# A change to a kernel

A Trainium2 kernel in raw Bass. Each change is traced through the code before it is run; then its result is given, and at the end why.

## The inputs

From the reference program:

~~~python
D_MODEL = 1024
BATCH = 1
SEQ = 512
DEPTH = 1
HEAD_DIM = 64
FOX_HEADS = 8
NSA_HEADS = 8
NSA_KV_HEADS = 2
CMP_BLOCK = 32
CMP_STRIDE = 16
CMP_HIDDEN = 256
SLC_BLOCK = 64
SLC_TOPK = 16
WINDOW = 512
Q_BLOCK = 128
N_GROUPS = 4
EXPERTS_PER_GROUP = 4
N_EXPERTS = N_GROUPS * EXPERTS_PER_GROUP
TOP_K_IN_GROUP = 2
D_EXPERT = 512
RMS_EPS = 1e-6
NEG_INF = -1e30
FORCE_SCORE = 1e4
FOX_W = FOX_HEADS * HEAD_DIM
NSA_W = NSA_HEADS * HEAD_DIM
NSA_KV_W = NSA_KV_HEADS * HEAD_DIM
IN_COLS = (FOX_W, FOX_W, FOX_W, FOX_HEADS,
           NSA_W, NSA_KV_W, NSA_KV_W, NSA_KV_W, NSA_KV_W, NSA_KV_W, NSA_KV_W, 3 * NSA_HEADS,
           D_MODEL, D_MODEL)
D_IN = sum(IN_COLS)
GRID_W = 64
EPS = 1e-6
NEG_INF_2 = -1e30
NA_HEADS = 8
NA_HEAD_DIM = 64
NA_WIN_H = 8
NA_WIN_W = 16
NA_QBLOCK_W = 16
NA_BAND_W = NA_QBLOCK_W + NA_WIN_W
NA_WIDTH = NA_HEADS * NA_HEAD_DIM
MLA_HEADS = 8
MLA_QK_NOPE = 64
MLA_QK_ROPE = 32
MLA_V_DIM = 64
MLA_Q_LORA = 256
MLA_KV_LORA = 128
MLA_QBLOCK = 128
def setup_inputs(seed=0):
    out = dict(first_inputs(seed))
    for name, value in second_inputs(seed + 1).items():
        if name != "x":
            out[name + "_2"] = value
    return out
def setup_inputs(seed=0):
    import zlib
    import numpy as np
    out = dict(_drawn_inputs(seed))
    spreads = {}
    factors = {'fox_q_g': 8.0,
     'fox_k_g': 4.316,
     'nsa_q_g': 8.0,
     'nsa_k_g': 7.517,
     'cmp_k_pos': 2.889,
     'b_group': 2.86,
     'b_router': 8.0,
     'mla_q_norm_g_2': 2.893,
     'ffn2_post_g_2': 3.368}
    for name, (base, spread) in spreads.items():
        noise = np.random.default_rng([zlib.crc32(name.encode()), seed]).standard_normal(out[name].shape)
        drawn = base * np.exp(spread * noise) if base else spread * noise
        out[name] = __import__('jax').numpy.asarray(drawn.astype(out[name].dtype))
    for name, factor in factors.items():
        out[name] = (out[name] * factor).astype(out[name].dtype)
    return out
~~~

## The kernel

This version passes the check below. Parts that the changes do not touch are left out, as marked.

~~~python
import numpy as np
P = 128
T, D = 512, 1024
NT = T // P
KD = D // P
H, DH = 8, 64
NE, NG, EPG, FE = 16, 4, 4, 512
NSLOT_BLOCKS = (2 * T + NE * (P - 1)) // P
F = 2816
NF = F // P
NCMP = 31
NEG = -1e30
STATIC = NE - 1
LAG = 2
CONSTS = {}
def _place(name, width):
    CONSTS[name] = (sum(w for _, w in CONSTS.values()), width)
for _name, _width in (("ident", P), ("flip", P), ("ones_upper", 896), ("dist", T), ("diag_mask", P),
                      ("cmp_dist", NT * NCMP), ("cmp_valid", 1), ("tri16", 256), ("iota_block", 8), ("slot_of", 16), ("over_of", 16),
# ... lines 20 to 25 stand in the diff
    tab = {}
    tab["ident"] = np.eye(P)
    tab["flip"] = np.eye(P)[::-1]
    tab["ones_upper"] = (p <= np.arange(896)[None] - 384)
    off = np.arange(T)[None] - 384 - p
# ... lines 31 to 46 left out
        tab[name] = fn(ang).astype(f).reshape(NT, P, 16).transpose(1, 0, 2).reshape(P, -1)
    masks = []
    for c0, band in ((0, 0), (16, 8), (48, 32)):
        col = c0 + np.arange(16)
        start = np.clip(col - 8, 0, 48)
        key = band + np.arange(32)
        ok = (key[None] >= start[:, None]) & (key[None] < start[:, None] + 16)
# ... lines 54 to 60 stand in the diff
    units, through = [], []
    own = [0]
    def unit(pieces, sem=None, value=None):
        if len(pieces) == 1:
            at, width, src = pieces[0]
# ... lines 66 to 115 left out
AT_COMPRESS, AT_MIX, AT_OUT, AT_FFN1 = 12, 16, 28, 32
# ... lines 117 to 120 left out
RAW = 2
JOBS = ([("ga", j) for j in range(8)] + [("fu", j) for j in range(8)] + [("gb", j) for j in range(8)]
# ... lines 123 to 125 left out
def fill_plan():
    items = [x for job in JOBS[:24] for x in job_items(job)]
    plan, at = [], 0
# ... lines 129 to 136 left out
def build_blocks(nc, w, out):
# ... lines 138 to 140 left out
    ALU, ACT, AX = mybir.AluOpType, mybir.ActivationFunctionType, mybir.AxisListType
    ds = bass.ds
    def sb(name, shape, dt=f32):
        return nc.alloc_sbuf_tensor(name, shape, dt)
    def view(ap, dims, off=0):
        return bass.AP(tensor=ap.tensor, offset=ap.offset + off, ap=[ap.ap[0]] + dims)
    const = sb("const", [P, NCONST])
# ... lines 148 to 150 left out
    isml = sb("isml", [P, 64], i32)
    sums = sb("sums", [P, 8])
    nmax = sb("nmax", [P, 8])
# ... lines 154 to 158 left out
    X_AT, H_AT, G_AT, RAW_AT, HT_AT, A_AT = 0, 4096, 8192, 10240, 22528, 30720
    LO_AT, HI_AT, AR = RAW_AT + 4096, RAW_AT + 8192, 17808
    areas = []
    for name, at, end in (("xarea", X_AT, H_AT), ("harea", H_AT, G_AT), ("garea", G_AT, RAW_AT), ("warea", RAW_AT, HT_AT),
                          ("tarea", HT_AT, A_AT), ("arena", A_AT, A_AT + AR)):
# ... lines 164 to 179 left out
    def whole(at, *shape):
        return area(at, shape, 0)
    def part(at, *shape):
        return area(at, shape, 1)
    def carve(at, *shape):
        return whole(A_AT + at, *shape)
    arena = areas[-1][2]
    xres, hn, gain = whole(X_AT, NT, D), whole(H_AT, NT, D), whole(G_AT, 2, D)
# ... lines 188 to 192 left out
    def c_(name):
        at, width = CONSTS[name]
        return const[:, at:at + width]
    ident, flip, upper, dist, diag_mask = (c_(n) for n in ("ident", "flip", "ones_upper", "dist", "diag_mask"))
    one_col = upper[:, 895:896]
    qT, kT, vf = carve(0, 4, T), carve(2048, 4, T), carve(4096, NT, 512)
    nqT, kkT = carve(6144, 4, T), carve(8192, 4, T)
# ... lines 200 to 206 stand in the diff
    blk_hi = [part(A_AT + 13440 + 1024 * k, 16, 62) for k in range(2)]
    blk_lo = [part(A_AT + 15488 + 1024 * k, 16, 62) for k in range(2)]
    hid = whole(X_AT + 2048, 2, 256)[0:62]
    hidc = whole(X_AT + 2560, 2, 2, 62)
    kcn = whole(X_AT + 2816, 2 * P)[0:NCMP]
    kcs, kcs_sq = whole(X_AT + 3072, P)[0:NCMP], whole(X_AT + 3200, P)[0:NCMP]
    PT = whole(H_AT, 2, 4, T)
    PB, tab, cumT = whole(X_AT, 4, T), whole(X_AT + 2048, 4, T), carve(13440 + 3 * T, T)
# ... lines 215 to 220 left out
    gates = small[:, 72:168]
    gcol = small[:, 168:172]
    posT = small[:, 172:204]
# ... lines 224 to 230 stand in the diff
    hid_hi, hid_lo = part(A_AT, HALF, T), part(A_AT + HALF * T, HALF, T)
    sgb = carve(2 * HALF * T, 2, T)
    qT2, kT2, Vband = carve(0, 4, T), carve(2048, 4, T), carve(4096, 4, 1024)
    v2, PB2 = carve(8192, NT, 512), carve(8192, 4, T)
    xrev = carve(10240, H, 384)
# ... lines 236 to 241 left out
    qTm, kTm, vm = carve(0, H, T), carve(4096, H, T), carve(8192, NT, 512)
    cT_hi, cT_lo = part(HT_AT + 4 * T, 3, T), part(HT_AT + KD * T + 4 * T, 3, T)
    PBm, zero_tab = carve(10240, 4, T), carve(12288, T)
    qz, kf = carve(12800, NT, 768), whole(H_AT, NT, 768)
    ropes = whole(H_AT + 3072, 4, 256)
# ... lines 247 to 257 stand in the diff
        blk_ready blk_high blk_low cmp_psum gelu_done hidt_psum hidc_ready cmp2_psum kcn_ready kcn_psum kct_ready
# ... lines 259 to 266 stand in the diff
    s = {n: nc.alloc_semaphore(n) for n in names}
    units, through = weight_units(w)
    moe_in = [s[f"moe{i}"] for i in range(12)]
    raw_in = [s[f"raw{i}"] for i in range(RAW)]
    def moe_unit(b, i):
        if isinstance(b, int):
            count = 6 if b else 4
            if i >= count:
                b, i = b + 1, i - count
            n = 6 * b - 2 + i if b else i
            if b < STATIC:
                return n, n % 12, n // 12 + 1
        elif i >= 6:
            b, i = b + 1, i - 6
        return 6 * b - 2 + i, 6 + i, b - 7
    def moe_high(b, i):
# ... lines 283 to 285 left out
        if not (isinstance(n, int) and n < 2):
            act.wait_ge(s["moe_done"], n - 1)
        act.activation(w_hi[:, parity, :], moe_raw[slot], ACT.Copy).then_inc(s["moe_hi"], 1)
    def moe_low(b, i):
        dve, parity = nc.vector, i % 2
        n, slot, _ = moe_unit(b, i)
        dve.wait_ge(s["moe_hi"], n + 1)
        dve.tensor_tensor(w_lo[:, parity, :], moe_raw[slot], w_hi[:, parity, :].bitcast(f32), ALU.subtract)\
            .then_inc(s["moe_lo"], 1)
    def unit_through(eng, u, i=0):
        sem, value = through[u]
        eng.wait_ge(s[sem], i + value)
    def split_high(u, i=0):
        act = nc.scalar
        act.wait_ge(raw_in[u % RAW], 32 * (u // RAW + 1) + (i * 16))
        if u >= 2:
            unit_through(act, u - 2, i)
        act.activation(w_hi[:, u % 2, :], raw[:, u % RAW, :], ACT.Copy).then_inc(s["split_hi"], 1)
# ... lines 304 to 316 left out
    def make_phase(name):
# ... lines 318 to 322 left out
        for pair in range(len(heads) // 2):
            kind = heads[2 * pair][0]
# ... lines 325 to 328 left out
            for br in branches:
# ... lines 330 to 333 left out
                for i in range(NT):
                    for e_, h in enumerate(both):
# ... lines 336 to 338 left out
                        if kind in ("fox", "nsa") and br != "cmp":
# ... lines 340 to 342 left out
                            st.update(lhsT=q_of[:, P * i:P * i + P], rhs=k_of[:, 0:n], keys=n, mask=kind == "fox",
                                      blocks=[(P * j, P) for j in range(i + 1)])
# ... lines 345 to 347 left out
                        elif br == "cmp":
                            st.update(lhsT=half(nqT, h)[:, h // 2, P * i:P * i + P], rhs=half(kcT, h)[:, kv, :], keys=NCMP,
                                      blocks=[(0, NCMP)], rows=NCMP, table=c_("cmp_dist"), shift=NCMP * i,
# ... lines 351 to 357 left out
                        else:
                            st.update(lhsT=qTm[0:96, h, P * i:P * i + P], rhs=kTm[0:96, h, :], keys=T, table=zero_tab,
                                      blocks=[(P * j, P) for j in range(NT)])
# ... lines 361 to 381 left out
        return dict(name=name, units=units, steps=steps, groups=groups, pb={"first": PB, "na": PB2, "mla": PBm}[name],
                    tab={"first": [tab[:, k, :] for k in range(4)], "na": tab2, "mla": None}[name], n_pairs=len(heads) // 2)
# ... lines 384 to 386 left out
        ph.update(n0=n_steps, u0=n_units, p0=n_pairs)
# ... lines 388 to 402 left out
    def attend_pe(pe, ph, table=None, fill=None):
        steps, units, n0, u0 = ph["steps"], ph["units"], ph["n0"], ph["u0"]
# ... lines 405 to 451 left out
    def attend_dve(dve, ph, evac, table=None, fill=None):
        steps, n0 = ph["steps"], ph["n0"]
# ... lines 454 to 488 left out
    def attend_act(act, ph, evac, table=None, fill=None, split=None):
        steps, n0, u0 = ph["steps"], ph["n0"], ph["u0"]
# ... lines 491 to 494 left out
        for d in range(rounds + LAG):
# ... lines 496 to 500 left out
            for m in range(2 * (d - LAG), 2 * (d - LAG) + 2):
                if 0 <= m:
                    st = steps[m]
                    u = u0 + st["u"]
                    act.wait_ge(s["pt_psum"], n0 + m + 1)
# ... lines 506 to 511 left out
            for m in range(2 * d, 2 * d + 2):
                if m < len(steps):
                    st = steps[m]
                    act.wait_ge(s["scored"], n0 + m + 1)
                    if n0 + m >= 8:
                        act.wait_ge(s["recd"], n0 + m - 7)
                    k = (n0 + m) % 8
                    p = ph["pb"][:, (n0 + m) % 4, 0:st["keys"]]
                    nc.scalar.activation(p, p, ACT.Exp, bias=nmax[:, k:k + 1], scale=-1.0,
                                         accum_out=sums[:, k:k + 1]).then_inc(s["expd"], 1)
# ... lines 522 to 526 left out
    def attend_pool(pool, ph):
        steps, n0 = ph["steps"], ph["n0"]
        for m, st in enumerate(steps):
            pool.wait_ge(s["recd"], n0 + m + 1)
# ... lines 531 to 538 left out
    def fill_unit(job):
        kind, j = job
        per, at = {"ga": (2, AT_MIX), "fu": (4, AT_MIX + 4), "gb": (2, AT_MIX + 6), "nu": (4, AT_MIX + 10)}[kind]
        return at + j // per
    def fill_bank(job):
        kind, j = job
# ... lines 545 to 549 left out
    assert ENDS[("ga", 4)] > 4 * NT + LAG - 1
    def free_tab(eng, ph, g):
        if g >= 4:
            eng.wait_ge(s["scored"], ph["n0"] + ph["groups"][g - 4]["end"])
# ... lines 554 to 560 stand in the diff
        def _(sp):
            def piece(u, at, src):
                k, cols = src.shape[1], src.shape[2]
                return raw[:, u % RAW, at:at + k * cols].rearrange("p (c n) -> p c n", c=k)
            def feed(u):
                if u >= RAW:
                    sp.wait_ge(s["split_lo"], u - RAW + 1)
                for at, width, src in units[u]:
                    k, cols = src.shape[1], src.shape[2]
                    if width == 288 and cols == 8:
                        dst = raw[:, u % RAW, 0:k * width].rearrange("p (c n) -> p c n", c=k)[:, :, at:at + cols]
                    else:
                        dst = raw[:, u % RAW, at:at + k * width].rearrange("p (c n) -> p c n", c=k)[:, :, 0:cols]
# ... lines 574 to 590 stand in the diff
            for u in range(AT_OUT + 2, AT_FFN1):
                feed(u)
            def expert_unit(b, i, e):
                n, slot, _ = moe_unit(b, i)
                name, h = (("w_gate", i) if i < 2 else ("w_up", i - 2) if i < 4 else ("w_down", i - 4))
                if isinstance(n, int) and n >= 12 and b < STATIC:
                    sp.wait_ge(s["moe_lo"], n - 11)
                elif not isinstance(n, int):
                    sp.wait_ge(s["moe_lo"], n - 5)
# ... lines 600 to 606 left out
            for i in range(4):
                if i == 0:
                    sp.wait_ge(s["pv_psum"], len(first["units"]))
                if i == 3:
                    sp.wait_ge(s["mixed"], 16)
                expert_unit(0, i, 0)
            for b in range(1, STATIC):
                for i in range(6):
                    n = moe_unit(b, i)[0]
# ... lines 616 to 629 stand in the diff
                    expert_unit(b, i, e)
                before = expert(b - 1)
                for i in range(4, 6):
                    expert_unit(b, i, before)
            final = expert(last)
            for i in range(2):
                n, slot, _ = moe_unit(last + 1, i)
                sp.wait_ge(s["moe_lo"], 6 * last + i)
# ... lines 638 to 644 stand in the diff
                    sp.wait_ge(s["split_lo"], i + (u - RAW + 1))
                    for k in range(2):
# ... lines 647 to 652 stand in the diff
                        gate_up_unit(3 + q, 4 * i)
# ... lines 654 to 660 stand in the diff
            ffn_half(0, "ffn2", AT_FFN2)
            ffn_half(1, "ffn2", AT_FFN2)
            for t in range(NT):
                sp.wait_ge(s["res_ready"], 4 * 4 + t + 1)
                sp.dma_start(out[0, t * P:(t + 1) * P, :], xres[:, t, :]).then_inc(s["out_dma"], 16)
            sp.wait_ge(s["out_dma"], 16 * NT)
        @block.gpsimd
        def _(pool):
            steps_done = counter()
            def chained(ins):
                steps_done[0] += 1
                ins.then_inc(s["pool_step"], 1)
                pool.wait_ge(s["pool_step"], steps_done[0])
            gains = ["norm_mix_g", "norm_ffn_g", "ffn1_pre_g_2", "ffn1_post_g_2", "mix_pre_g_2", "mix_post_g_2",
                     "ffn2_pre_g_2", "ffn2_post_g_2"]
            def load_gain(k):
                if k >= 2:
                    pool.wait_ge(s["gain_used"], k - 1)
# ... lines 679 to 685 stand in the diff
            for k, name in enumerate(("cmp_k_pos", "cmp_v_pos")):
                pool.dma_start(pos_raw[16 * k:16 * k + 16, :], w[name][0].rearrange("(c two) d -> c (two d)", two=2))\
                    .then_inc(s["pos_in"], 16)
            pool.dma_start(forget, w["b_forget"].partition_broadcast(P)[:, 0, :]).then_inc(s["misc_in"], 16)
            pool.dma_start(small[:, 526:526 + 4], w["b_group"].partition_broadcast(P)[:, 0, :]).then_inc(s["misc_in"], 16)
            pool.dma_start(small[:, 530:530 + 16], w["b_router"].partition_broadcast(P)[:, 0, :]).then_inc(s["misc_in"], 16)
            for k, name in enumerate(("cmp_k_w2", "cmp_v_w2")):
                pool.dma_start(cmp_w2[:, k, :, :], w[name][0].rearrange("(c p) d -> p c d", p=P)).then_inc(s["misc_in"], 16)
            pool.dma_start(small[:, 600:856], w["mla_q_norm_g_2"].partition_broadcast(P)[:, 0, :]).then_inc(s["misc_in"], 16)
            pool.dma_start(small[:, 856:984], w["mla_kv_norm_g_2"].partition_broadcast(P)[:, 0, :]).then_inc(s["misc_in"], 16)
            for k, name in enumerate(("na_out_norm_g_2", "mla_out_norm_g_2")):
                pool.dma_start(small[:, 984 + 4 * k:988 + 4 * k], w[name].rearrange("a (c p) -> p (a c)", p=P))\
                    .then_inc(s["misc_in"], 16)
# ... lines 699 to 701 left out
            for g, last in enumerate((4, 8, 16, 24)):
                pool.wait_ge(s["z_evac"], last)
# ... lines 704 to 708 left out
                    chained(nc.gpsimd.tensor_tensor(sq[:, :, 0:P], zc[:, :, 256:384], zc[:, :, 256:384], ALU.mult))
                    nc.gpsimd.tensor_tensor(sq[:, :, P:2 * P], zd[:, :, 0:P], zd[:, :, 0:P], ALU.mult)\
                        .then_inc(s["sq_done"], 1)
# ... lines 712 to 746 stand in the diff
            nc.gpsimd.memset(rpbs[0:120, :], 0.0).then_inc(s["rpb_zero"], 1)
            pool.wait_ge(s["rpb_zero"], 1)
            pool.dma_start(rpbs[0:120, 16:47], w["na_rpb_2"][0].rearrange("h a b -> (h a) b")).then_inc(s["rpb_in"], 16)
# ... lines 750 to 769 left out
        def _(pe):
            def to_features(k, ready=None):
                for t in range(NT):
                    pe.wait_ge(s["hn_ready"], 4 * k + t + 1)
# ... lines 774 to 778 left out
            pe.wait_ge(s["const_in"], 16)
            to_features(0)
            pe.wait_ge(s["hT_low_ready"], 8)
            pe.wait_ge(s["pos_in"], 32)
# ... lines 783 to 867 left out
            def fill_chunk(job, c):
                kind, j = job
                n, u, bank = JOBS.index(job), fill_unit(job), ps[fill_bank(job)]
                chunks_, width = (8, 256) if kind in ("ga", "gb") else (4, 512)
# ... lines 872 to 917 left out
            pe.wait_ge(s["res_ready"], 4)
# ... lines 919 to 925 left out
            mm.then_inc(s["route_psum"], 1)
            pe.wait_ge(s["chosen"], 1)
            ones = upper[:, 768:896]
            for j in range(NT):
                mm = nc.tensor.matmul(ps[2][:, 0:16], ones, rt[:, 16 * j:16 * j + 16], start=j == 0, stop=j == NT - 1)
            mm.then_inc(s["route_psum"], 1)
            nc.tensor.matmul(ps[1][:, 0:64], upper[:, 384:512], rt[:, 0:64], start=True, stop=False)
            for j in range(NT - 1):
# ... lines 934 to 939 stand in the diff
                    for c in range(4):
                        mm = nc.tensor.transpose(ps[2 + h_][:, P * c:P * c + P], view(Xb, [[KD, P]], 4 * h_ + c), ident)
                    mm.then_inc(s["xtr_psum"], 1)
            def gate_up(b):
                pe.wait_ge(s["xt_low"], 2 * b + 2)
                for i in range(4):
                    n = moe_unit(b, i)[0]
                    pe.wait_ge(s["moe_lo"], n + 1)
# ... lines 948 to 951 left out
                    mm.then_inc(s["moe_done"], 1)
            def hidden_features(b):
                pe.wait_ge(s["hb_ready"], b + 1)
                for c in range(4):
                    mm = nc.tensor.transpose(ps[6][:, P * c:P * c + P], view(hb, [[4, P]], c), ident)
                mm.then_inc(s["htr_psum"], 1)
# ... lines 958 to 964 stand in the diff
                    pe.wait_ge(s["moe_lo"], n + 1)
                    for c in (2 * i, 2 * i + 1):
                        for hf in range(2):
                            at = 1024 * (c % 2) + 512 * hf
                            mm = products(ps[4 + hf], HT_hi[:, c, :], HT_lo[:, c, :], w_hi[:, i % 2, at:at + 512],
                                          w_lo[:, i % 2, at:at + 512], c == 0, c == 3)
                    mm.then_inc(s["moe_done"], 1)
# ... lines 972 to 978 left out
            for b in range(STATIC):
                expert_round(b)
            pe.wait_ge(s["routed"], 1)
            last = last_block(pe)
# ... lines 983 to 989 stand in the diff
                evac = 24 * (g // 2) + 8 * (g % 2)
                u0 = (AT_FFN1, AT_FFN1 + UNITS, AT_FFN2, AT_FFN2 + UNITS)[g]
                def gate_up_unit(v, i=0):
                    u = u0 + v
                    pe.wait_ge(s["split_lo"], i + (u + 1))
                    if v >= 2:
                        pe.wait_ge(s["ff_hid"], i + (base + v - 1))
                    elif g % 2:
                        pe.wait_ge(s["f_evac"], evac - 8 + 2 * v + 2)
                    for k in range(2):
                        for c in range(KD):
                            mm = products(ps[2 * (v % 2) + k], *weights(u, 1024 * k + P * c, P),
                                          hT_hi[:, c, :], hT_lo[:, c, :], c == 0, c == KD - 1)
                    mm.then_inc(s["unit_done"], 1)
                for v in range(3):
                    gate_up_unit(v)
                with pe.Fori(0, 2) as i:
                    for q in range(4):
                        gate_up_unit(3 + q, 4 * i)
                for j in range(0, HALF, 2):
                    u = u0 + HALF + j // 2
                    n = min(2, HALF - j)
                    pe.wait_ge(s["split_lo"], u + 1)
                    if j == 0 and g % 2:
                        pe.wait_ge(s["f_evac"], evac)
                    if j > 0:
                        pe.wait_ge(s["ff_hid"], base + HALF)
                    else:
                        pe.wait_ge(s["ff_hid"], base + HALF - 1)
                    for m in (4, 5, 6, 7, 0, 1, 2, 3) if j == 0 else range(8):
                        t, hf = divmod(m, 2)
                        if j == 0 and m == 0:
                            pe.wait_ge(s["ff_hid"], base + HALF)
                        for c in range(j, j + n):
                            col = 512 * (n * hf + c - j)
                            mm = products(ps[m], hid_hi[:, c, P * t:P * t + P], hid_lo[:, c, P * t:P * t + P],
                                          *weights(u, col, 512), c == 0, c == HALF - 1)
                        if j + n == HALF:
                            mm.then_inc(s["fd_psum"], 1)
                    if j + n < HALF:
                        mm.then_inc(s["unit_done"], 1)
# ... lines 1031 to 1136 left out
        def _(act):
            steps_done, roots = counter(), counter()
            def chained(ins):
                steps_done[0] += 1
                ins.then_inc(s["act_step"], 1)
                act.wait_ge(s["act_step"], steps_done[0])
# ... lines 1143 to 1204 left out
            def fox_table(g):
# ... lines 1206 to 1209 left out
                nc.scalar.activation(tab[:, g % 4, :], ps[7], ACT.Copy).then_inc(s["fox_tab"], 1)
# ... lines 1211 to 1228 left out
            def fill(m):
                for job, end in ENDS.items():
                    kind, j = job
                    if end == m - 1 and kind in ("ga", "gb"):
                        act.wait_ge(s["fill_psum"], JOBS.index(job) + 1)
# ... lines 1234 to 1239 left out
            for j in range(8):
                act.wait_ge(s["mix_sum"], j + 1)
                nc.scalar.activation(hT_hi[:, j, :], mixtmp[:, j % 2, :], ACT.Copy).then_inc(s["mix_high"], 1)
# ... lines 1243 to 1248 left out
            act.wait_ge(s["exp_in"], 1)
            nc.scalar.activation(rt[:, 1024:1044], rt[:, 1024:1044], ACT.Exp).then_inc(s["exp_out"], 1)
            def slot_high(b):
                for h_ in range(2):
                    act.wait_ge(s["xtr_psum"], 2 * b + (h_ + 1))
                    nc.scalar.activation(XT_hi[:, 4 * h_:4 * h_ + 4, :], ps[2 + h_].rearrange("p (c q) -> p c q", c=4),
                                         ACT.Copy).then_inc(s["xt_ready"], 1)
            def y_high(b, done):
# ... lines 1257 to 1263 stand in the diff
                moe_high(b, 2)
                moe_high(b, 3)
                act.wait_ge(s["moe_done"], n0 + 2)
                if not zero:
                    act.wait_ge(s["hb_ready"], b)
                nc.scalar.activation(sg, ps[0], ACT.Silu).then_inc(s["silu_done"], 1)
# ... lines 1270 to 1275 left out
                act.wait_ge(s["htr_psum"], b + 1)
                nc.scalar.activation(HT_hi, ps[6].rearrange("p (c q) -> p c q", c=4), ACT.Copy).then_inc(s["hts_ready"], 1)
# ... lines 1278 to 1285 left out
            act.wait_ge(s["routed"], 1)
            last = last_block(act)
# ... lines 1288 to 1294 left out
            def ffn_half(g):
                base = HALF * g
                u0 = (AT_FFN1, AT_FFN1 + UNITS, AT_FFN2, AT_FFN2 + UNITS)[g]
                def chunk(v, i=0):
                    unit_through(act, u0 + v, i)
                    if v >= 2:
                        act.wait_ge(s["ff_hid"], i + (base + v - 1))
                    nc.scalar.activation(sgb[:, v % 2, :], ps[2 * (v % 2)], ACT.Silu).then_inc(s["ff_silu"], 1)
                    split_high(u0 + v + 2, i)
                    act.wait_ge(s["gated"], i + (base + v + 1))
                    at = hid_hi[:, v, :] if isinstance(i, int) else hid_hi[:, ds(i + v, 1), :].rearrange("p a q -> p (a q)")
                    nc.scalar.activation(at, sgb[:, v % 2, :], ACT.Copy).then_inc(s["hid_high"], 1)
                for v in range(3):
                    chunk(v)
                with act.Fori(0, 2) as i:
                    for q in range(4):
                        chunk(3 + q, 4 * i)
                for v in range(HALF + 2, UNITS):
                    split_high(u0 + v)
                if g < 3:
                    split_high(u0 + UNITS)
                if g % 2 == 0:
                    for m in range(8):
                        t, hf = divmod(m, 2)
                        act.wait_ge(s["fd_psum"], 8 * g + m + 1)
                        nc.scalar.activation(hn[:, t, 512 * hf:512 * hf + 512], ps[m], ACT.Copy).then_inc(s["f_evac"], 1)
                    split_high(u0 + UNITS + 1)
# ... lines 1322 to 1377 left out
        def _(dve):
            steps_done, roots, gains_used, norms = counter(), counter(), counter(), counter()
            V = nc.vector
            def chained(ins):
                steps_done[0] += 1
                ins.then_inc(s["dve_step"], 1)
                dve.wait_ge(s["dve_step"], steps_done[0])
# ... lines 1385 to 1623 left out
            V.tensor_tensor(rt[:, 0:64], M[0], M[1], ALU.add).then_inc(s["chosen"], 1)
            gd = rt[:, 1024:1040].rearrange("p (t n) -> p t n", t=R)
            chained(V.tensor_tensor(gd, logits[:, :, 0:4], bc(top_g, 4), ALU.subtract))
            V.tensor_tensor(rt[:, 1040:1044], top2, top1, ALU.subtract).then_inc(s["exp_in"], 1)
            dve.wait_ge(s["exp_out"], 1)
            den, wts = rt[:, 1044:1048], rt[:, 1048:1056]
# ... lines 1630 to 1636 left out
            dve.wait_ge(s["route_psum"], 2)
            count, nov, off, over = rt[:, 448:464], rt[:, 464:480], rt[:, 480:496], rt[:, 496:512]
# ... lines 1639 to 1648 left out
            dve.wait_ge(s["route_psum"], 3)
            slot, beyond = rt[:, 800:864], rt[:, 944:1008]
            rank, by_tok = ps[1][:, 0:64].rearrange("p (t e) -> p t e", t=R), "p (t e) -> p t e"
            chained(V.scalar_tensor_tensor(out=beyond.rearrange(by_tok, t=R), in0=rank, scalar=float(P),
                                           in1=view(over, [[0, R], [1, 16]]), op0=ALU.is_gt, op1=ALU.mult))
            chained(V.tensor_tensor(slot.rearrange(by_tok, t=R), rank, view(c_("slot_of"), [[0, R], [1, 16]]), ALU.add))
            chained(V.tensor_tensor(slot, slot, beyond, ALU.add))
            pos = rt[:, 864:872]
# ... lines 1657 to 1663 stand in the diff
            eb = rt[:, 1600:1610]
            chained(V.tensor_reduce(eb[:, 2:10], cmp_, AX.X, ALU.add))
# ... lines 1666 to 1684 stand in the diff
                for i in (2, 3, 4):
                    moe_low(b, i)
                dve.wait_ge(s["silu_done"], b + 1)
                dve.wait_ge(s["moe_done"], n0 + 4)
                V.tensor_tensor(hb, ps[1], sg, ALU.mult).then_inc(s["hb_ready"], 1)
# ... lines 1690 to 1692 left out
                if not zero:
                    moe_low(b, 6)
                moe_low(b, 5 if zero else 7)
# ... lines 1696 to 1719 stand in the diff
            norm_rows()
            free_gain(12)
            split_low(AT_FFN1 + 1)
            low_features(2)
            def ffn_half(g):
                base = HALF * g
                u0 = (AT_FFN1, AT_FFN1 + UNITS, AT_FFN2, AT_FFN2 + UNITS)[g]
                def chunk(v, i=0):
                    dve.wait_ge(s["ff_silu"], i + (base + v + 1))
                    V.tensor_tensor(sgb[:, v % 2, :], ps[2 * (v % 2) + 1], sgb[:, v % 2, :], ALU.mult).then_inc(s["gated"], 1)
                    split_low(u0 + v + 2, i)
                    dve.wait_ge(s["hid_high"], i + (base + v + 1))
                    lo, hi = (a[:, v, :] if isinstance(i, int) else a[:, ds(i + v, 1), :].rearrange("p a q -> p (a q)")
                              for a in (hid_lo, hid_hi))
                    V.tensor_tensor(lo, sgb[:, v % 2, :], hi.bitcast(f32), ALU.subtract).then_inc(s["ff_hid"], 1)
                for v in range(3):
                    chunk(v)
                with dve.Fori(0, 2) as i:
                    for q in range(4):
                        chunk(3 + q, 4 * i)
                for v in range(HALF + 2, UNITS):
                    split_low(u0 + v)
                if g % 2 == 0:
                    split_low(u0 + UNITS)
                    split_low(u0 + UNITS + 1)
                else:
                    for m in range(8):
                        t, hf = divmod(m, 2)
                        part = hn[:, t, 512 * hf:512 * hf + 512]
                        dve.wait_ge(s["fd_psum"], 8 * g + m + 1)
                        V.tensor_tensor(part, ps[m], part, ALU.add).then_inc(s["f_evac"], 1)
                    if g == 1:
                        split_low(u0 + UNITS)
# ... lines 1753 to 1774 left out
            V.memset(nmax[:, 0:1], 0.0).then_inc(s["cn_ready"], 1)
# ... lines 1776 to 1856 left out
def kernel(**inputs):
# ... lines 1858 to 1864 left out
    w["consts"] = nc.dram_tensor("in_consts", arrays["in_consts"].shape, _mybir.dt.float32, kind="ExternalInput").ap()
# ... lines 1866 to 1873 left out
~~~

## The check

Each version is built for the chip and then run in the instruction-level simulator with its race detector on. The run must end, and the outputs must be finite and agree with the reference within bounds. A version can fail by a data race, a semaphore race, a deadlock, NaN or inf, wrong values, a read of memory that it has not written, or a refusal by the build. The simulator fills memory that was never written with NaN and refuses most reads of bytes that still belong to an earlier tile.

## Change 1, to the kernel above

~~~diff
--- before.py
+++ after.py
@@ -20,6 +20,9 @@
                       ("iota4", 4), ("cos", NT * 16), ("sin", NT * 16), ("na_mask", 3 * 256)):
     _place(_name, _width)
 NCONST = sum(w for _, w in CONSTS.values())
+NB1 = NSLOT_BLOCKS + 1
+LISTS = dict(bound=(0, NB1), block=(NB1, NB1), row=(2 * NB1, P), assigned=(2 * NB1 + P, 8))
+NLIST = 2 * NB1 + P + 8
 def shape_constants():
     f = np.float32
     p = np.arange(P)[:, None]
@@ -54,7 +57,11 @@
         m = np.where(ok, 0.0, NEG)
         masks.append(np.broadcast_to(m[None, :, None, :], (8, 16, 8, 32)).reshape(P, 256))
     tab["na_mask"] = np.concatenate(masks, axis=1)
-    return np.concatenate([np.asarray(tab[n], f).reshape(P, w) for n, (_, w) in CONSTS.items()], axis=1)
+    j = np.arange(8)
+    lists = [np.broadcast_to(P * np.arange(NB1)[None], (P, NB1)), np.broadcast_to(1.0 + np.arange(NB1)[None], (P, NB1)),
+             np.broadcast_to(np.arange(P)[None] - float(P), (P, P)), 2 * (P * (j % 4)[None] + p) + j[None] // 4 + 1.0]
+    return np.concatenate([np.asarray(tab[n], f).reshape(P, w) for n, (_, w) in CONSTS.items()]
+                          + [np.asarray(a, f) for a in lists], axis=1)
 def weight_units(w):
     def chunks(m, c0, c1, lo, hi):
         return m[c0 * P:c1 * P, lo:hi].rearrange("(c p) n -> p c n", p=P)
@@ -200,7 +207,6 @@
     zc, zd = carve(10240, NT, 512), carve(12288, NT, 288)
     zs = [carve(13440, NT, 512), carve(15488, NT, 512), whole(X_AT, NT, 512)]
     pos_raw = carve(15488, P)[0:32]
-    zeros = carve(17536, 256)
     zk, sq = hn[:, 0:2, :].rearrange("p a b -> p (a b)").rearrange("p (t n) -> p t n", t=NT), \
         hn[:, 2:4, :].rearrange("p a b -> p (a b)").rearrange("p (t n) -> p t n", t=NT)
     blk = whole(X_AT, 2, 16 * 62)
@@ -224,7 +230,13 @@
     kcT = small[:, 208:270].rearrange("p (g n) -> p g n", g=2)
     vcmp = small[0:NCMP, 270:398]
     pos_turned = small[:, 400:432]
-    Xb, Yb, Yg, rt = carve(0, D), carve(6144, D), carve(7168, 4, D), carve(15360, 2048)
+    Xb, Yb, rt = carve(0, D), carve(6144, D), carve(15360, 2048)
+    Yt = [carve(7168, 2 * D), carve(9216, 2 * D), whole(HT_AT, 2 * D), whole(HT_AT + 2 * D, 2 * D)]
+    listc, in_row = carve(1024, NLIST), carve(4096, 8 * P)
+    def l_(name):
+        at, width = LISTS[name]
+        return listc[:, at:at + width]
+    y_list, x_list, y_now, x_now = isml[:, 0:NB1], isml[:, NB1:2 * NB1], isml[:, 61:62], isml[:, 62:63]
     XT_hi, XT_lo = part(A_AT + 2048, KD, P), part(A_AT + 3072, KD, P)
     sg, hb = carve(4096, 512), carve(4608, 512)
     HT_hi, HT_lo = part(A_AT + 5120, 4, P), part(A_AT + 5632, 4, P)
@@ -247,11 +259,11 @@
     sq_mla = carve(12800, 4, T)
     psum = nc.alloc_psum_tensor("psum", [P, 8, 512], f32)
     ps = [psum[:, i, :] for i in range(8)]
-    Xs = nc.dram_tensor("x_slots", (24 * P, D), f32, kind="Internal").ap()
-    Ys = nc.dram_tensor("y_slots", (NSLOT_BLOCKS * P, D), f32, kind="Internal").ap()
+    Xn = nc.dram_tensor("x_normed", (T, D), f32, kind="Internal").ap()
+    Ya = nc.dram_tensor("y_assigned", (2 * T, D), f32, kind="Internal").ap()
     Rp = nc.dram_tensor("rpb_padded", (H * 15, 64), f32, kind="Internal").ap()
     names = """x_in const_in moe0 moe1 moe2 moe3 moe4 moe5 moe6 moe7 moe8 moe9 moe10 moe11
-        moe_hi moe_lo moe_done y_stored gain_in0 gain_in1 gain_used head_gain_in pos_in misc_in
+        moe_hi moe_lo moe_done gain_in0 gain_in1 gain_used head_gain_in pos_in misc_in
         route_in hn_ready ht_psum ht_ready hT_low_ready var_ready root_ready dve_step act_step pool_step
         raw0 raw1 split_hi split_lo unit_done
         sumsq z_psum z_evac sq_done sq_used head_ready tr_psum tr_evac pos_psum pos_evac
@@ -259,8 +271,8 @@
         fox_u fox_l lf_ready gate_raw gates_ready cum_psum cum_ready
         tab_psum fox_tab na_tab mla_tab score_psum scored expd recd scaled pt_psum pt_ready pv_psum o_high o_evac o_sq
         fill_psum tan_done mix_sum mix_high mixed mix_psum res_ready
-        route_psum chosen exp_in exp_out slots_ready routed zero_ready zero_out scattered x_slot xtr_psum xt_ready xt_low
-        silu_done hb_ready htr_psum hts_ready hts_low yb_ready yb_high y_out y_back0 y_back1 y_back2 y_back3 y_used
+        route_psum chosen exp_in exp_out spread listed list_in routed xn_out columns x_slot xtr_psum xt_ready xt_low
+        silu_done hb_ready htr_psum hts_ready hts_low yb_high y_out y_back0 y_back1 y_back2 y_back3 y_used
         ff_silu gated hid_high ff_hid fd_psum f_evac
         z2_psum z2_evac rpb_in rpb_out rpb_zero xrev_in band_in cn_ready cn_psum ct_ready ct_low
         mla_psum mla_evac roped mt_psum mt_act mt_dve nrm_psum o2_psum o2_first out_dma""".split()
@@ -554,7 +566,7 @@
     def counter():
         return [0]
     def last_block(eng):
-        return eng.value_load(isml[0:1, 32:33], min_val=STATIC, max_val=NSLOT_BLOCKS - 1)
+        return eng.value_load(isml[0:1, 60:61], min_val=STATIC, max_val=NSLOT_BLOCKS - 1)
     block = nc.Block()
     with block, nc.allow_non_contiguous_dma(reason="gains of heads and outputs, a column each"):
         @block.sync
@@ -574,17 +586,11 @@
                     sp.dma_start(dst, src).then_inc(raw_in[u % RAW], 16)
             for t in range(NT):
                 sp.dma_start(xres[:, t, :], w["x"][0, t * P:(t + 1) * P, :]).then_inc(s["x_in"], 16)
-            sp.dma_start(const[:, :], w["consts"]).then_inc(s["const_in"], 16)
+            sp.dma_start(const[:, :], w["consts"][:, 0:NCONST]).then_inc(s["const_in"], 16)
             for u in range(AT_MIX):
                 feed(u)
-            sp.wait_ge(s["zero_ready"], 1)
             for u in range(AT_MIX, AT_OUT + 2):
                 feed(u)
-                k = u - AT_MIX
-                if k < 8:
-                    slots, a = (Xs, 24) if k < 4 else (Ys[2 * T:, :], NSLOT_BLOCKS - 2 * T // P)
-                    sp.dma_start(slots.rearrange("(a p) (k n) -> k p a n", p=P, k=4)[k % 4],
-                                 view(zeros, [[0, a], [1, 256]])).then_inc(s["zero_out"], 16)
             sp.wait_ge(s["pt_psum"], len(first["steps"]))
             for t in range(NT):
                 sp.dma_start(xres[:, t, :], w["x"][0, t * P:(t + 1) * P, :]).then_inc(s["x_in"], 16)
@@ -616,14 +622,17 @@
                     if n in (4, 5):
                         sp.wait_ge(s["split_lo"], AT_OUT + n - 1)
                     if n == 6:
+                        for t in range(NT):
+                            sp.wait_ge(s["hn_ready"], 4 + t + 1)
+                            sp.dma_start(Xn[t * P:(t + 1) * P, :], hn[:, t, :]).then_inc(s["xn_out"], 16)
                         sp.wait_ge(s["route_psum"], 1)
                     if n == 10:
-                        sp.wait_ge(s["scattered"], 16 * 8)
+                        sp.wait_ge(s["xn_out"], 16 * NT)
                     expert_unit(b, i, b if i < 4 else b - 1)
             sp.wait_ge(s["routed"], 1)
             last = last_block(sp)
             def expert(b):
-                return sp.value_load(isml[0:1, ds(b - STATIC + 9, 1)], min_val=0, max_val=NE - 1)
+                return sp.value_load(isml[0:1, ds(b - STATIC + 51, 1)], min_val=0, max_val=NE - 1)
             with sp.Fori(STATIC, last + 1) as b:
                 e = expert(b)
                 for i in range(4):
@@ -638,7 +647,7 @@
                 src = w["w_down"][0][ds(final, 1), :, :].rearrange("o (p c) f -> p (o c) f", p=P)
                 sp.dma_start(moe_raw[slot].rearrange("p (c f) -> p c f", c=2), src[:, 2 * i:2 * i + 2, :])\
                     .then_inc(moe_in[slot], 16)
-            def ffn_half(g, name, at):
+            def ffn_half(g, name, at, behind=None):
                 gu, first_chunk, u0 = w[name + "_w_gu_2"][0], HALF * g, at + UNITS * g
                 def gate_up_unit(v, i):
                     u = u0 + v
@@ -647,6 +656,8 @@
                         src = gu[:, ds(i * P + ((first_chunk + v) * P + k * F), P)].rearrange("(c p) n -> p c n", p=P)
                         sp.dma_start(piece(u, 1024 * k, src), src).then_inc(raw_in[u % RAW], 16)
                 for v in range(3):
+                    if v == RAW and behind:
+                        behind()
                     feed(u0 + v)
                 with sp.Fori(0, 2) as i:
                     for q in range(4):
@@ -654,7 +665,12 @@
                 for v in range(HALF, UNITS):
                     feed(u0 + v)
             sp.wait_ge(s["moe_lo"], 78)
-            ffn_half(0, "ffn1", AT_FFN1)
+            def load_assigned():
+                sp.wait_ge(s["y_out"], 16 * last + 16)
+                for t in range(NT):
+                    sp.dma_start(Yt[t], Ya[2 * P * t:2 * P * t + 2 * P, :].rearrange("(p k) d -> p (k d)", k=2))\
+                        .then_inc(s[f"y_back{t}"], 16)
+            ffn_half(0, "ffn1", AT_FFN1, load_assigned)
             ffn_half(1, "ffn1", AT_FFN1)
             for u in range(AT_MID, AT_FFN2):
                 feed(u)
@@ -679,7 +695,6 @@
                 pool.dma_start(gain[:, k % 2, :], w[gains[k]].partition_broadcast(P)[:, 0, :])\
                     .then_inc(s[f"gain_in{k % 2}"], 16)
             load_gain(0)
-            nc.gpsimd.memset(zeros, 0.0).then_inc(s["zero_ready"], 1)
             for k, name in enumerate(("fox_q_g", "fox_k_g", "nsa_q_g", "nsa_k_g")):
                 for a in (0, 64):
                     pool.dma_start(gcol[a:a + 64, k:k + 1], w[name].rearrange("a d -> d a")).then_inc(s["head_gain_in"], 16)
@@ -712,35 +727,49 @@
             attend_pool(pool, first)
             pool.wait_ge(s["mixed"], 16)
             load_gain(1)
-            pool.wait_ge(s["slots_ready"], 1)
-            pool.wait_ge(s["zero_out"], 128)
-            for k in range(2):
-                for t in range(NT):
-                    pool.indirect_dma_start(Xs[:, :], bass.IndirectOffsetOnAxis(ap=isml[:, 4 * k + t:4 * k + t + 1], axis=0),
-                                            hn[:, t, :], None).then_inc(s["scattered"], 16)
-            pool.wait_ge(s["scattered"], 16 * 8)
-            pool.dma_start(Xb, Xs[0:P, :]).then_inc(s["x_slot"], 16)
-            pool.wait_ge(s["xtr_psum"], 2)
-            pool.dma_start(Xb, Xs[P:2 * P, :]).then_inc(s["x_slot"], 16)
+            pool.dma_start(listc, w["consts"][:, NCONST:NCONST + NLIST]).then_inc(s["list_in"], 16)
+            x_bound, y_bound = pool.to_reg(T - 1), pool.to_reg(2 * T - 1)
+            def gather(index):
+                pool.indirect_dma_start(Xb, None, Xn[:, :], bass.IndirectOffsetOnAxis(ap=index, axis=0),
+                                        bounds_check=x_bound, oob_is_err=False).then_inc(s["x_slot"], 16)
+            def scatter(index):
+                pool.indirect_dma_start(Ya[:, :], bass.IndirectOffsetOnAxis(ap=index, axis=0), Yb, None,
+                                        bounds_check=y_bound, oob_is_err=False).then_inc(s["y_out"], 16)
+            def column(now, b):
+                at = isml[:, ds(b, 1)]
+                nc.gpsimd.tensor_tensor(now, at, at, ALU.bitwise_or).then_inc(s["columns"], 1)
+            def pause(k):
+                nc.gpsimd.tensor_tensor(sums[:, k:k + 1], sums[:, 2:3], sums[:, 2:3], ALU.mult).then_inc(s["columns"], 1)
+            pool.wait_ge(s["listed"], 2)
+            pool.wait_ge(s["xn_out"], 16 * NT)
+            gather(x_list[:, 0:1])
+            for b in range(STATIC):
+                pool.wait_ge(s["xtr_psum"], 2 * b + 2)
+                gather(x_list[:, b + 1:b + 2])
+                if b > 0:
+                    pool.wait_ge(s["yb_high"], b)
+                    scatter(y_list[:, b - 1:b])
             pool.wait_ge(s["routed"], 1)
             last = last_block(pool)
-            with pool.Fori(1, last + 1) as b:
+            nc.gpsimd.memset(sums[:, 0:1], 0.0).then_inc(s["columns"], 4 * STATIC)
+            with pool.Fori(STATIC, last + 1) as b:
+                pool.wait_ge(s["y_out"], 16 * b - 16)
+                column(y_now, b - 1)
                 pool.wait_ge(s["xtr_psum"], 2 * b + 2)
-                pool.dma_start(Xb, Xs[ds(P * b + P, P), :]).then_inc(s["x_slot"], 16)
-                pool.wait_ge(s["yb_ready"], b)
+                column(x_now, b + (NB1 + 1))
+                pool.wait_ge(s["columns"], 4 * b + 2)
+                pause(0)
+                gather(x_now)
                 pool.wait_ge(s["yb_high"], b)
-                pool.dma_start(Ys[ds(P * b - P, P), :], Yb).then_inc(s["y_out"], 16)
-            pool.wait_ge(s["yb_ready"], last + 1)
+                pause(1)
+                scatter(y_now)
+            pool.wait_ge(s["y_out"], 16 * last)
+            column(y_now, last)
             pool.wait_ge(s["yb_high"], last + 1)
-            pool.dma_start(Ys[ds(P * last, P), :], Yb).then_inc(s["y_out"], 16)
-            pool.wait_ge(s["y_stored"], 1)
-            for t in range(NT):
-                for k in range(2):
-                    n = 2 * t + k
-                    if n >= 4:
-                        pool.wait_ge(s["res_ready" if k else "y_used"], (4 if k else 0) + t - 1)
-                    pool.indirect_dma_start(Yg[:, n % 4, :], None, Ys[:, :], bass.IndirectOffsetOnAxis(
-                        ap=isml[:, 4 * k + t:4 * k + t + 1], axis=0)).then_inc(s[f"y_back{n % 4}"], 16)
+            pause(0)
+            pool.wait_ge(s["columns"], 4 * last + 6)
+            pause(1)
+            scatter(y_now)
             for k in range(2, 5):
                 load_gain(k)
             pool.wait_ge(s["fd_psum"], 16)
@@ -934,6 +963,11 @@
                 mm = nc.tensor.matmul(ps[1][:, 16 * (j + 1):64], ones, view(rt, [[0, NT - 1 - j], [1, 16]], 16 * j),
                                       start=False, stop=j == NT - 2)
             mm.then_inc(s["route_psum"], 1)
+            pe.wait_ge(s["spread"], 2)
+            for j in range(2 * NT):
+                mm = nc.tensor.matmul(ps[7][:, 0:NB1], in_row[:, P * j:P * j + P], rt[:, 1280 + NB1 * j:1280 + NB1 * j + NB1],
+                                      start=j == 0, stop=j == 2 * NT - 1)
+            mm.then_inc(s["route_psum"], 1)
             def slot_features(b):
                 pe.wait_ge(s["x_slot"], 16 * b + 16)
                 for h_ in range(2):
@@ -958,7 +992,6 @@
             def down(b, first_unit):
                 pe.wait_ge(s["hts_low"], b + 1)
                 if not (isinstance(b, int) and b == 0):
-                    pe.wait_ge(s["yb_ready"], b)
                     pe.wait_ge(s["yb_high"], b)
                 for i in range(2):
                     n = moe_unit(b + 1, first_unit + i)[0]
@@ -983,7 +1016,6 @@
             with pe.Fori(STATIC, last + 1) as b:
                 expert_round(b)
             down(last, 0)
-            pe.wait_ge(s["yb_ready"], last + 1)
             pe.wait_ge(s["yb_high"], last + 1)
             def ffn_half(g):
                 base = HALF * g
@@ -1257,7 +1289,7 @@
                 act.wait_ge(s["moe_done"], done)
                 if not (isinstance(b, int) and b == 0):
                     act.wait_ge(s["y_out"], 16 * b)
-                nc.scalar.activation(Yb[:, 0:512], ps[4], ACT.Copy).then_inc(s["yb_high"], 1)
+                nc.scalar.activation(Yb, psum[:, 4:6, :].rearrange("p a b -> p (a b)"), ACT.Copy).then_inc(s["yb_high"], 1)
             def expert_round(b):
                 zero = isinstance(b, int) and b == 0
                 n0 = moe_unit(b, 0)[0]
@@ -1657,7 +1689,26 @@
             for k in range(2):
                 chained(V.tensor_tensor(rt[:, 880:944], slot, M[k], ALU.mult))
                 chained(V.tensor_reduce(pos[:, 4 * k:4 * k + 4], rt[:, 880:944].rearrange("p (t e) -> p t e", t=R), AX.X, ALU.add))
-            V.tensor_copy(isml[:, 0:8], pos).then_inc(s["slots_ready"], 1)
+            dve.wait_ge(s["list_in"], 16)
+            reached = rt[:, 1280:1280 + 8 * NB1].rearrange("p (j b) -> p j b", j=8)
+            blocks, low_row = rt[:, 1488:1496], rt[:, 1496:1504]
+            def per_block(name):
+                return view(l_(name), [[0, 8], [1, LISTS[name][1]]])
+            def of_assigned(ap, n):
+                return ap.unsqueeze(2).to_broadcast([P, 8, n])
+            chained(V.tensor_tensor(reached, of_assigned(pos, NB1), per_block("bound"), ALU.is_ge))
+            chained(V.tensor_reduce(blocks, reached, AX.X, ALU.add))
+            chained(V.scalar_tensor_tensor(out=low_row, in0=blocks, scalar=-float(P), in1=pos, op0=ALU.mult, op1=ALU.add))
+            V.tensor_tensor(in_row.rearrange("p (j n) -> p j n", j=8), of_assigned(low_row, P), per_block("row"), ALU.is_equal)\
+                .then_inc(s["spread"], 1)
+            chained(V.tensor_tensor(reached, of_assigned(blocks, NB1), per_block("block"), ALU.is_equal))
+            V.tensor_tensor(reached, reached, of_assigned(l_("assigned"), NB1), ALU.mult).then_inc(s["spread"], 1)
+            unused, entry = rt[:, 1504:1504 + NB1], ps[7][:, 0:NB1]
+            dve.wait_ge(s["route_psum"], 4)
+            chained(V.tensor_scalar(unused, entry, 0.0, float(1 << 21), ALU.is_equal, ALU.mult))
+            V.scalar_tensor_tensor(out=y_list, in0=entry, scalar=-1.0, in1=unused, op0=ALU.add, op1=ALU.add).then_inc(s["listed"], 1)
+            dve.wait_ge(s["listed"], 1)
+            V.tensor_scalar(x_list, y_list, 1, None, ALU.arith_shift_right).then_inc(s["listed"], 1)
             cmp_ = rt[:, 1152:1280].rearrange("p (b e) -> p b e", b=8)
             chained(V.tensor_tensor(cmp_, view(off, [[0, 8], [1, 16]]),
                                     c_("iota_block").unsqueeze(2).to_broadcast([P, 8, 16]), ALU.is_le))
@@ -1666,19 +1717,14 @@
             chained(V.tensor_scalar(eb[:, 2:10], eb[:, 2:10], float(NE - 1), None, ALU.min))
             for k in range(2):
                 chained(V.memset(eb[:, k:k + 1], float(STATIC - 1 + k)))
-            V.tensor_scalar(isml[:, 32:33], off[:, 15:16], float(STATIC), None, ALU.add)
-            V.tensor_copy(isml[:, 8:18], eb).then_inc(s["routed"], 1)
+            V.tensor_scalar(isml[:, 60:61], off[:, 15:16], float(STATIC), None, ALU.add)
+            V.tensor_copy(isml[:, 50:60], eb).then_inc(s["routed"], 1)
             def slot_low(b):
                 for h_ in range(2):
                     part = XT_lo[:, 4 * h_:4 * h_ + 4, :], XT_hi[:, 4 * h_:4 * h_ + 4, :]
                     dve.wait_ge(s["xt_ready"], 2 * b + (h_ + 1))
                     V.tensor_tensor(part[0], ps[2 + h_].rearrange("p (c q) -> p c q", c=4), part[1].bitcast(f32), ALU.subtract)\
                         .then_inc(s["xt_low"], 1)
-            def y_copy(b, done):
-                dve.wait_ge(s["moe_done"], done)
-                if not (isinstance(b, int) and b == 0):
-                    dve.wait_ge(s["y_out"], 16 * b)
-                V.tensor_copy(Yb[:, 512:1024], ps[5]).then_inc(s["yb_ready"], 1)
             def expert_round(b):
                 zero = isinstance(b, int) and b == 0
                 n0 = moe_unit(b, 0)[0]
@@ -1696,24 +1742,18 @@
                 dve.wait_ge(s["hts_ready"], b + 1)
                 V.tensor_tensor(HT_lo, ps[6].rearrange("p (c q) -> p c q", c=4), HT_hi.bitcast(f32), ALU.subtract)\
                     .then_inc(s["hts_low"], 1)
-                if not zero:
-                    y_copy(b - 1, n0 + 6)
             slot_low(0)
             for b in range(STATIC):
                 expert_round(b)
             last = last_block(dve)
             with dve.Fori(STATIC, last + 1) as b:
                 expert_round(b)
-            y_copy(last, moe_unit(last + 1, 1)[0] + 1)
-            dve.wait_ge(s["y_out"], 16 * last + 16)
-            V.memset(nmax[:, 0:1], 0.0).then_inc(s["y_stored"], 1)
             for t in range(NT):
+                dve.wait_ge(s[f"y_back{t}"], 16)
                 for k in range(2):
-                    n = 2 * t + k
-                    dve.wait_ge(s[f"y_back{n % 4}"], 16 * (n // 4 + 1))
                     if k:
                         dve.wait_ge(s["y_used"], t + 1)
-                    V.scalar_tensor_tensor(out=xres[:, t, :], in0=Yg[:, n % 4, :], scalar=wts[:, 4 * k + t:4 * k + t + 1],
+                    V.scalar_tensor_tensor(out=xres[:, t, :], in0=Yt[t][:, D * k:D * k + D], scalar=wts[:, 4 * k + t:4 * k + t + 1],
                                            in1=xres[:, t, :], op0=ALU.mult, op1=ALU.add)\
                         .then_inc(s["res_ready" if k else "y_used"], 1)
             split_low(AT_FFN1)
~~~

### Trace

1. Hunks in order.
 - Constants: NSLOT_BLOCKS = (1024+2032)//128 = 23, NB1 = 24, NLIST = 24+24+128+8 = 184. Four lists are appended after the NCONST columns.
 - `zeros` goes, and `Yg` becomes `Yt[0..3]`. `listc` sits at arena 1024..1208 and `in_row` at 4096..5120. `isml` is relaid: 0:24 y_list, 24:48 x_list, 50:60 experts, 60 last, 61 y_now, 62 x_now.
 - DRAM: `Xn` (512 rows) and `Ya` (1024 rows) replace `Xs` and `Ys`.
 - Semaphores: y_stored, slots_ready, zero_ready, zero_out, scattered and yb_ready go; spread, listed, list_in, xn_out and columns come.
 - sync: zero fills go, `Xn` stores come at n == 6, and `load_assigned` runs at v == 2 of the first FFN half.
 - gpsimd: list load, gathers with bounds, scatters, and the `column` and `pause` helpers.
 - tensor: eight matmuls into ps[7][:, 0:24]; yb_ready waits go.
 - scalar: one copy of banks 4 and 5 into Yb.
 - vector: list building, no `y_copy`, combine from `Yt`.

2. Are the lists right? `reached` counts bounds 128b <= pos, so blocks = floor(pos/128)+1. low_row = pos-128*blocks lies in -128..-1, and the row list is -128..-1. The block list is 1..24. For pos = 300: blocks 3, column 2, low_row -84, row 44, and 2*128+44 = 300. `assigned` for j = 4k+t is 2(128t+p)+k+1, matching `pos[:, 4*k:4*k+4]`. The matmul contracts tokens, one-hot in row against value in block, so ps[7][row, block] holds id+1 or 0. Every value is an integer at most 1024, with one nonzero term in the sum. Correct.

3. Unused entries: -1+2^21 = 2097151 for y, and 1048575 after the shift for x. Both exceed the bounds 1023 and 511, so they are skipped. Used ids give token = id>>1. `tensor_scalar(x_list, y_list, 1, None, ALU.arith_shift_right)` is int32 in and out, on the Vector engine.

4. Space in `rt`: reached 1280..1472, blocks 1488, low_row 1496, unused 1504..1528, cmp_ 1152..1280, eb 1600. Nothing overlaps. `in_row` shares bytes with sg and hb. sg is first written after moe_done n0+2, and the tensor engine reaches that after the `in_row` matmuls, as its matmuls complete in program order. Closed.

5. Do skipped rows read unwritten memory? Xb is arena 0..1024, and gather 0 leaves the rows past the count alone. Those bytes were written earlier in the kernel, on 128 partitions and finite. A slot row only affects its own output row, and that row is skipped by the scatter. No NaN source is printed.

6. Vector chain: `in_row` follows chained low_row. The rewrite of `reached` is chained, then multiplied, spread = 2. The tensor engine waits spread 2, increments route_psum to 4, and the vector waits 4. `listed` 1 is waited on before the shift, then 2. list_in 16 depends only on gpsimd passing mixed 16. There is no cycle. Nothing printed in the rounds uses ps[7]; they use banks 0 to 6. What scratch the left-out normalisation keeps near arena 1024 cannot be seen.

7. `Xn` stores: n == 6 is b = 1, i = 2. sync waits hn_ready 5..8, stores four tiles, and xn_out reaches 64. The wait at n == 10 for 64 covers reuse of those bytes, replacing scattered 128. The first gather waits listed 2 and the full 64; a partial count is never used.

8. Static gpsimd loop.
 - b = 0: xtr_psum 2, gather column 1.
 - b = 1: xtr_psum 4, gather 2, yb_high 1, scatter 0.
 - b = 14: xtr_psum 30, gather 15, yb_high 14, scatter 13.
 The next gather always precedes the yb_high wait, so slot features of the following block can proceed.

9. Dynamic loop. The memset sets columns to 60.
 - b = 15: y_out 224 = 14 scatters, column(y_now, 14) gives 61. xtr_psum 32, column 15+25 = 40 is x_list[16], giving 62. The wait is 4*15+2 = 62. pause gives 63, then the gather; the second pause gives 64, then the scatter.
 - b = 16 waits 66 = 64+2. With last = 22, the column 47 is inside x_list.
 - Tail: y_out 16*last, columns 4last+5, then 4last+6 which is awaited, then scatter(last).
 y_now is rewritten only after the previous scatter completed. x_now is rewritten only after the previous gather was consumed by transposes.

10. Are the pool operands legal? `bitwise_or` on int32 `isml` is SBUF only, and `pause` multiplies fp32 SBUF columns. GpSimd is barred from PSUM, which neither touches. The Trainium skill does not say whether 32-bit bitwise runs on GpSimd. The overview of the Trainium skill gives 1 as the compute increment, yet the memset adds 60. Whether the builder enforces that is not printed. Both remain build risks, not findings.

11. Do the pauses race on `sums`? The pool already waited recd for every step of the first phase. The later exps that write sums come in the next phase, after tables that need `rpb_zero`, whose memset follows the last pause on the same queue. The multiply reads a finite exp sum.

12. Removed yb_ready waits: the scalar copy now covers both banks and 1024 columns. `down` waits yb_high b before rewriting banks 4 and 5, and the FFN waits last+1. The copy's moe_done value is partly left out, but the increment sits after the hf = 1 product, and bank 4 already needed the second unit. The copy's y_out 16*b wait precedes overwriting Yb. A two-bank read by one instruction is allowed.

13. `load_assigned`: feeds 0 and 1 go first, then y_out 16*last+16. Final weights in slots 6 and 7 may share HT_AT bytes with Yt[2..3]; the last scatter follows yb_high, moe_done and moe_lo, so those reads are over. All 1024 rows of Ya are written before the load. Row 256t+2p+k lands in Yt[t][p, Dk:], and weight column 4k+t matches. Each y_back{t} counts one DMA. hT is rewritten only after the combine. The vector waits for feed 0 only after the combine, so no cycle forms.

14. Expert indices: base 51 reads eb[1] at b = 15 as base 9 did, and `expert(b - 1)` reads 50. `last` is at 60, written just before the routed increment.

15. No fault follows from the printed lines. The riskiest new access is the Ya load into Yt over expert weight bytes, closed by `sp.wait_ge(s["y_out"], 16 * last + 16)`. The residual risk is a build refusal over the bitwise op or the increment of 60. The forecast is a pass.

Verdict before the run: it passes the check (chance of passing: 72 in 100).

### Result

The version was refused by the build.

~~~text
AssertionError: tensor_tensor on nc.gpsimd: bitwise_or on dt.int32 tiles has no Pool-engine integer datapath (neuron-cc: NCC_EBIR039 "Integer operation bitwise_or with dtype int32 not supported on Pool engine"); the 32-bit integer ops there are add, subtract, mult, divide and pow; the bit-vector ops and bypass run on nc.vector.tensor_tensor, mod and abs_max on neither engine's tensor_tensor
  line 1911, in kernel: build_blocks(nc, w, out)
  line 683, in build_blocks: @block.gpsimd
  line 757, in _: column(y_now, b - 1)
  line 740, in column: nc.gpsimd.tensor_tensor(now, at, at, ALU.bitwise_or).then_inc(s["columns"], 1)
~~~

## Trying a fix

The build refuses `nc.gpsimd.tensor_tensor(now, at, at, ALU.bitwise_or)` at line 740, reached through `column(y_now, b - 1)` at line 757. `isml` is int32, and the message allows Pool only add, subtract, mult, divide and pow among 32-bit integer operations. The change added this line. Step 10 left it as a build risk without deciding it. The bitwise or of a column with itself only copies that column into a fixed address for the indirect DMA. A repair that leaves the waits as they are must therefore copy one int32 column unchanged, on the Pool queue, with the same single increment of `columns`. `nc.gpsimd.tensor_copy` does that. Moving the operation to Vector would need new waits between queues. `column` serves all three calls, and `pause` multiplies fp32, so no other printed Pool line has the slip.

~~~diff
--- before.py
+++ after.py
@@ -738,5 +738,5 @@
             def column(now, b):
                 at = isml[:, ds(b, 1)]
-                nc.gpsimd.tensor_tensor(now, at, at, ALU.bitwise_or).then_inc(s["columns"], 1)
+                nc.gpsimd.tensor_copy(now, at).then_inc(s["columns"], 1)
             def pause(k):
                 nc.gpsimd.tensor_tensor(sums[:, k:k + 1], sums[:, 2:3], sums[:, 2:3], ALU.mult).then_inc(s["columns"], 1)
~~~

The refused operation is gone, while operands, queue order and the counts 4*b+2 and 4*last+6 stay the same. The largest entry is 2097151, below 2^24, so even an fp32 path copies it exactly. The memset adding 60 was already built before line 757. Remaining risks are later refusals in the Vector list building or a race around `sums`, `y_now` and `x_now` that the build stop hid. A pass is more likely than not. Chance of passing: 71 in 100.

The patched version failed with a data race.

~~~text
RaceCondition: Single-core race (core 0)
WRITE(sums) without proper synchronization with prior op WRITE(sums) which is Pool instruction #196, but this WRITE is only synchronized with Pool instructions through #195.
Prior Instruction I-1290 :  PL TensorTensor wait:S[columns]>=R[Pool_tmp_1287] out=[dt.float32@sums_set:[[8, 128], [1, 1]]] in=[dt.float32@sums_set+2:[[8, 128], [1, 1]], dt.float32@sums_set+2:[[8, 128], [1, 1]]] op=AluOpType.mult  update:S[columns]++1
Current Instruction I-1310 :  PL TensorTensor wait:S[yb_high]>=R[Pool_tmp_1307] out=[dt.float32@sums_set:[[8, 128], [1, 1]]] in=[dt.float32@sums_set+2:[[8, 128], [1, 1]], dt.float32@sums_set+2:[[8, 128], [1, 1]]] op=AluOpType.mult  update:S[columns]++1
~~~

### A second try, on top of the first

The refusal is gone; a race that it hid now shows. Prior I-1290, Pool #196, waits on `columns` and writes `sums[:, 0:1]`: the loop's `pause(0)`. Current I-1310 waits on `yb_high` and writes it again: the tail's `pause(0)`. The last iteration's wait for `4 * b + 2` counts its two column copies, hence Pool through #195, but not #196. No later wait on `columns` precedes the tail's `pause(0)`; the change placed `4 * last + 6` behind it. The loop ends at 60 + 4 * (last - 14) = 4 * last + 4, and the tail's `column` makes 4 * last + 5. Waiting for that count first orders both pauses behind the loop's writes of `sums`. The `yb_high` wait then goes before `pause(1)`, still ahead of the scatter. Inside the loop, the next iteration's wait already counts both earlier pauses.

~~~diff
--- before.py
+++ after.py
@@ -766,7 +766,7 @@
             pool.wait_ge(s["y_out"], 16 * last)
             column(y_now, last)
+            pool.wait_ge(s["columns"], 4 * last + 5)
+            pause(0)
             pool.wait_ge(s["yb_high"], last + 1)
-            pause(0)
-            pool.wait_ge(s["columns"], 4 * last + 6)
             pause(1)
             scatter(y_now)
~~~

The wait for 4 * last + 5 counts every increment made so far, so it can be met and covers both loop pauses and the last copy of `y_now`. The scatter still follows the `yb_high` wait, and no instruction or buffer is added. The remaining risk lies in accesses the stopped run may not have reached: the loads into `Yt`, the combine, and the next phase's use of `sums`. A pass is likely but not certain. Chance of passing: 73 in 100.

The patched version passed the check.

The run confirms that the build accepts the Pool `tensor_copy` and that the race on `sums` is gone; the patched version was not run on a chip. The patch cures both faults for the check. The two writes of `sums[:, 0:1]` store the same product in a scratch column, and no printed line reads it between them, so the printed lines show no value that this race spoils. The reordered tail waits were tested together with the copy. No buffer is added and no part of the change is given up; the loop's own pauses need no mending, since its next wait counts them.

## Why change 1 failed

The rule of the first fault is the builder's: a `tensor_tensor` is refused for some triples of engine, op and dtype. Before the change, Pool's block loop addressed DRAM with `ds(P * b + P, P)`, so it needed no integer column.

The second fault has another rule: program order on Pool's queue does not order two writes of the same bytes for the race detector. A wait or an explicit drain must order the later write behind the earlier one. Before the change, none of the printed Pool lines wrote `sums`.

On a chip. The build refuses this version, so no program exists and nothing reaches a chip.

The trace in hindsight. Step 10 reached the right line but left the op as an undecided build risk. Step 15 was false: it said that no fault follows from the printed lines and forecast a pass, with the legality of a new operation still open and the unordered writes of `sums` in print.

The line was printed in full: `isml` is `i32`, the engine is `nc.gpsimd`, the op is `bitwise_or`. The skill pages leaned against it. They describe raw-bit AND, OR and XOR for the Vector engine, while the GPSIMD page of the Trainium skill names add as an exact 32-bit integer `TENSOR_TENSOR`.

Step 10's other suspicion, the memset increment of `4 * STATIC` = 60, did not hold: the patched version keeps it and passes.

Step 11 missed the second fault. It asked whether the pauses race with the exps of other phases, and not with each other. Step 9 recounted the tail correctly, but read its last wait only as a count that can be met. It did not ask which write came before that wait.

The recounts in step 9 hold: columns 61 and 62 against a wait of 62 at b = 15, and `x_list[16]` from index 40.

To carry over. When a change adds an elementwise op on an integer tile, check the triple of engine, ALU op and dtype; an int32 column can be copied on Pool with `tensor_copy`. When a dummy Pool instruction writes a scratch column again, find the wait or explicit drain that orders it behind the previous write, also where a loop hands over to its tail.
